# Reordered ScalarE and VectorE start-up: x scaling against first weight rounding, a Gelu table preload, and the place of the gain2 and cvec preparation

A Trainium2 kernel in raw Bass, reviewed for correctness before it was run.

## The reference

~~~python
import jax, jax.numpy as jnp
from jax import lax
import numpy as np
D_MODEL = 1024
BATCH = 1
SEQ = 512
DEPTH = 1
CHUNK = 64
SG_BLOCK = 128
A_WIDTH = 1024
A_GROUPS = 8
A_GROUP_DIM = A_WIDTH // A_GROUPS
B_WIDTH = 1024
B_GROUPS = 8
CONV_WIDTH = 3
D_FF = 4 * D_MODEL
N_BRANCHES = 2
EPS = 1e-6
IN_COLS = 2 * A_WIDTH + 3 * B_WIDTH + N_BRANCHES * D_MODEL
def rmsnorm(x, g):
    xf = x.astype(jnp.float32)
    y = xf * lax.rsqrt(jnp.mean(xf * xf, axis=-1, keepdims=True) + EPS)
    return (y * g.astype(jnp.float32)).astype(x.dtype)
def chunk_mask():
    c = jnp.arange(SG_BLOCK) // CHUNK
    return c[None, :] <= c[:, None]
def spatial_gating(u, v, w_s, b_s):
    bsz, s, _ = v.shape
    vb = v.reshape(bsz, s // SG_BLOCK, SG_BLOCK, A_GROUPS, A_GROUP_DIM)
    w = jnp.where(chunk_mask()[None], w_s, jnp.zeros_like(w_s))
    mixed = jnp.einsum('gij,bnjgc->bnigc', w, vb) + b_s.T[None, None, :, :, None]
    return u * mixed.reshape(bsz, s, A_WIDTH)
def causal_dwconv(z, w):
    s = z.shape[1]
    zp = jnp.pad(z, ((0, 0), (CONV_WIDTH - 1, 0), (0, 0)))
    y = w[0] * zp[:, 0:s]
    for k in range(1, CONV_WIDTH):
        y = y + w[k] * zp[:, k:k + s]
    return y
def first_inputs(seed: int = 0) -> dict:
    key = jax.random.key(seed)
    ks = jax.random.split(key, 16)
    f32 = jnp.float32
    nrm = lambda k, shape, scale: jax.random.normal(k, shape, f32) * scale
    return {
        "x": nrm(ks[0], (BATCH, SEQ, D_MODEL), 1.0),
        "norm_mix_g": 1.0 + nrm(ks[1], (DEPTH, D_MODEL), 0.1),
        "w_in": nrm(ks[2], (DEPTH, D_MODEL, IN_COLS), D_MODEL ** -0.5),
        "b_gate": nrm(ks[3], (DEPTH, N_BRANCHES * D_MODEL), 0.01),
        "norm_v_g": 1.0 + nrm(ks[4], (DEPTH, A_WIDTH), 0.1),
        "w_s": nrm(ks[5], (DEPTH, A_GROUPS, SG_BLOCK, SG_BLOCK), SG_BLOCK ** -0.5),
        "b_s": 1.0 + nrm(ks[6], (DEPTH, A_GROUPS, SG_BLOCK), 0.1),
        "conv_w": nrm(ks[7], (DEPTH, CONV_WIDTH, B_WIDTH), CONV_WIDTH ** -0.5),
        "w_proj_a": nrm(ks[8], (DEPTH, A_WIDTH, D_MODEL), A_WIDTH ** -0.5),
        "w_proj_b": nrm(ks[9], (DEPTH, B_WIDTH, D_MODEL), B_WIDTH ** -0.5),
        "w_out": nrm(ks[10], (DEPTH, D_MODEL, D_MODEL), D_MODEL ** -0.5),
        "norm_ff_g": 1.0 + nrm(ks[11], (DEPTH, D_MODEL), 0.1),
        "w_ff1": nrm(ks[12], (DEPTH, D_MODEL, D_FF), D_MODEL ** -0.5),
        "w_ff2": nrm(ks[13], (DEPTH, D_FF, D_MODEL), D_FF ** -0.5),
        "norm_final_g": 1.0 + nrm(ks[14], (D_MODEL,), 0.1),
    }
def first_block(x, norm_mix_g, w_in, b_gate, norm_v_g, w_s, b_s, conv_w, w_proj_a, w_proj_b,
              w_out, norm_ff_g, w_ff1, w_ff2, norm_final_g):
    split_at = [A_WIDTH, 2 * A_WIDTH, 2 * A_WIDTH + B_WIDTH, 2 * A_WIDTH + 2 * B_WIDTH,
                2 * A_WIDTH + 3 * B_WIDTH, 2 * A_WIDTH + 3 * B_WIDTH + D_MODEL]
    for l in range(DEPTH):
        h = rmsnorm(x, norm_mix_g[l])
        proj = jnp.einsum('bsd,dc->bsc', h, w_in[l])
        u, v, bg, cg, xs, ga, gb = jnp.split(proj, split_at, axis=-1)
        ga = ga + b_gate[l, :D_MODEL]
        gb = gb + b_gate[l, D_MODEL:]
        u = jax.nn.gelu(u, approximate=False)
        v = rmsnorm(jax.nn.gelu(v, approximate=False), norm_v_g[l])
        a = spatial_gating(u, v, w_s[l], b_s[l])
        c = bg * causal_dwconv(cg * xs, conv_w[l])
        m = (jax.nn.sigmoid(ga) * jnp.einsum('bsc,cd->bsd', a, w_proj_a[l])
             + jax.nn.sigmoid(gb) * jnp.einsum('bsc,cd->bsd', c, w_proj_b[l]))
        x = x + jnp.einsum('bsd,de->bse', m, w_out[l])
        hf = rmsnorm(x, norm_ff_g[l])
        z = jax.nn.relu(jnp.einsum('bsd,df->bsf', hf, w_ff1[l]))
        x = x + jnp.einsum('bsf,fd->bsd', z * z, w_ff2[l])
    return rmsnorm(x, norm_final_g)
Q_BLOCK = 128
SB_HEAD_DIM = 64
SB_HEADS = (D_MODEL // 2) // SB_HEAD_DIM
SB_WIDTH = SB_HEADS * SB_HEAD_DIM
GLA_HEADS = 4
GLA_DV = (D_MODEL // 2) // GLA_HEADS
GLA_DK = GLA_DV // 2
GLA_VWIDTH = GLA_HEADS * GLA_DV
GLA_KWIDTH = GLA_HEADS * GLA_DK
GLA_GATE_RANK = 16
GLA_TAU = 16.0
MIX_WIDTH = SB_WIDTH + GLA_VWIDTH
D_FF_2 = 2816
N_MOD = 6
IN_SPLITS = (SB_WIDTH, SB_WIDTH, SB_WIDTH,
             GLA_KWIDTH, GLA_KWIDTH, GLA_VWIDTH,
             GLA_VWIDTH, GLA_GATE_RANK)
IN_WIDTH = sum(IN_SPLITS)
def rms_norm(x, gain):
    xf = x.astype(jnp.float32)
    n = xf * lax.rsqrt(jnp.mean(xf * xf, axis=-1, keepdims=True) + EPS)
    return (n * gain.astype(jnp.float32)).astype(x.dtype)
def modulate(h, shift, scale):
    return h * (1 + scale[:, None, :]) + shift[:, None, :]
def stick_breaking_attention(q, k, v):
    B, S, H, d = q.shape
    q = q.transpose(0, 2, 1, 3)
    k = k.transpose(0, 2, 1, 3)
    v = v.transpose(0, 2, 1, 3)
    scale = d ** -0.5
    outs = []
    for i in range(S // Q_BLOCK):
        start = i * Q_BLOCK
        end = start + Q_BLOCK
        qb = q[:, :, start:end]
        kb = k[:, :, :end]
        vb = v[:, :, :end]
        z = jnp.einsum('bhqd,bhkd->bhqk', qb, kb).astype(jnp.float32) * scale
        t_pos = start + jnp.arange(Q_BLOCK)
        s_pos = jnp.arange(end)
        mask = s_pos[None, :] < t_pos[:, None]
        log_one_minus = jnp.where(mask, jax.nn.log_sigmoid(-z), 0.0)
        shifted = jnp.concatenate(
            [log_one_minus[..., 1:], jnp.zeros_like(log_one_minus[..., :1])], axis=-1)
        between = lax.cumsum(shifted, axis=3, reverse=True)
        weights = jnp.where(mask, jnp.exp(jax.nn.log_sigmoid(z) + between), 0.0)
        outs.append(jnp.einsum('bhqk,bhkd->bhqd', weights.astype(vb.dtype), vb))
    o = jnp.concatenate(outs, axis=2)
    return o.transpose(0, 2, 1, 3).reshape(B, S, H * d)
def gla_chunk_causal(q, k, v, log_alpha):
    B, S, H, dk = q.shape
    dv = v.shape[-1]
    nc = S // CHUNK
    qc = q.reshape(B, nc, CHUNK, H, dk).astype(jnp.float32) * (dk ** -0.5)
    kc = k.reshape(B, nc, CHUNK, H, dk).astype(jnp.float32)
    vc = v.reshape(B, nc, CHUNK, H, dv).astype(jnp.float32)
    la = log_alpha.reshape(B, nc, CHUNK, H, dk).astype(jnp.float32)
    cum = jnp.cumsum(la, axis=2)
    total = cum[:, :, -1]
    k_dec = kc * jnp.exp(total[:, :, None] - cum)
    chunk_kv = jnp.einsum('bnchk,bnchv->nbhkv', k_dec, vc)
    chunk_decay = jnp.exp(total).transpose(1, 0, 2, 3)
    def step(state, inp):
        decay, kv = inp
        state = decay[..., None] * state + kv
        return state, state
    s0 = jnp.zeros((B, H, dk, dv), jnp.float32)
    _, states = lax.scan(step, s0, (chunk_decay, chunk_kv))
    o = jnp.einsum('bnchk,nbhkv->bnchv', qc, states)
    return o.reshape(B, S, H * dv)
def causal_depthwise_conv(u, w, b):
    S = u.shape[1]
    up = jnp.pad(u, ((0, 0), (CONV_WIDTH - 1, 0), (0, 0)))
    out = b
    for j in range(CONV_WIDTH):
        out = out + w[j] * up[:, j:j + S]
    return out
def second_inputs(seed: int = 0) -> dict:
    key = jax.random.key(seed)
    ks = jax.random.split(key, 18)
    def nrm(k, shape, scale):
        return jax.random.normal(k, shape, jnp.float32) * scale
    L, D = DEPTH, D_MODEL
    return {
        "x": nrm(ks[0], (BATCH, SEQ, D), 1.0),
        "c": nrm(ks[1], (BATCH, D), 1.0),
        "w_ada": nrm(ks[2], (L, D, N_MOD * D), 0.5 * D ** -0.5),
        "b_ada": nrm(ks[3], (L, N_MOD * D), 0.01),
        "g_norm1": 1.0 + nrm(ks[4], (L, D), 0.02),
        "w_in": nrm(ks[5], (L, D, IN_WIDTH), D ** -0.5),
        "w_fg2": nrm(ks[6], (L, GLA_GATE_RANK, GLA_KWIDTH), GLA_GATE_RANK ** -0.5),
        "b_fg2": nrm(ks[7], (L, GLA_KWIDTH), 0.1),
        "g_gla_out": 1.0 + nrm(ks[8], (L, GLA_VWIDTH), 0.02),
        "w_out": nrm(ks[9], (L, MIX_WIDTH, D), MIX_WIDTH ** -0.5),
        "g_norm2": 1.0 + nrm(ks[10], (L, D), 0.02),
        "w_up": nrm(ks[11], (L, D, 2 * D_FF_2), D ** -0.5),
        "w_conv": nrm(ks[12], (L, CONV_WIDTH, 2 * D_FF_2), CONV_WIDTH ** -0.5),
        "b_conv": nrm(ks[13], (L, 2 * D_FF_2), 0.01),
        "w_down": nrm(ks[14], (L, D_FF_2, D), D_FF_2 ** -0.5),
        "g_final": 1.0 + nrm(ks[15], (D,), 0.02),
    }
def second_block(x, c, w_ada, b_ada, g_norm1, w_in, w_fg2, b_fg2, g_gla_out, w_out,
              g_norm2, w_up, w_conv, b_conv, w_down, g_final):
    B, S, _ = x.shape
    offsets = np.cumsum(IN_SPLITS)[:-1].tolist()
    for l in range(DEPTH):
        mod = jax.nn.silu(c) @ w_ada[l] + b_ada[l]
        shift1, scale1, gate1, shift2, scale2, gate2 = jnp.split(mod, N_MOD, axis=-1)
        h = modulate(rms_norm(x, g_norm1[l]), shift1, scale1)
        proj = h @ w_in[l]
        sb_q, sb_k, sb_v, gq, gk, gv, gg, gf = jnp.split(proj, offsets, axis=-1)
        o_sb = stick_breaking_attention(
            sb_q.reshape(B, S, SB_HEADS, SB_HEAD_DIM),
            sb_k.reshape(B, S, SB_HEADS, SB_HEAD_DIM),
            sb_v.reshape(B, S, SB_HEADS, SB_HEAD_DIM))
        log_alpha = jax.nn.log_sigmoid(
            (gf @ w_fg2[l] + b_fg2[l]).astype(jnp.float32)) / GLA_TAU
        o_gla = gla_chunk_causal(
            gq.reshape(B, S, GLA_HEADS, GLA_DK),
            gk.reshape(B, S, GLA_HEADS, GLA_DK),
            gv.reshape(B, S, GLA_HEADS, GLA_DV),
            log_alpha.reshape(B, S, GLA_HEADS, GLA_DK))
        oh = o_gla.reshape(B, S, GLA_HEADS, GLA_DV)
        oh = oh * lax.rsqrt(jnp.mean(oh * oh, axis=-1, keepdims=True) + EPS)
        o_gla = (oh.reshape(B, S, GLA_VWIDTH) * g_gla_out[l].astype(jnp.float32)
                 ).astype(x.dtype) * jax.nn.silu(gg)
        mixed = jnp.concatenate([o_sb.astype(x.dtype), o_gla], axis=-1) @ w_out[l]
        x = x + (1 + gate1[:, None, :]) * mixed
        h2 = modulate(rms_norm(x, g_norm2[l]), shift2, scale2)
        u = causal_depthwise_conv(h2 @ w_up[l], w_conv[l], b_conv[l])
        val, gte = jnp.split(u, 2, axis=-1)
        x = x + (1 + gate2[:, None, :]) * ((val * jax.nn.silu(gte)) @ w_down[l])
    return rms_norm(x, g_final)
def setup_inputs(seed=0):
    out = dict(first_inputs(seed))
    for name, value in second_inputs(seed + 1).items():
        if name != "x":
            out[name + "_2"] = value
    return out
def reference(
    x, norm_mix_g, w_in, b_gate, norm_v_g, w_s, b_s, conv_w, w_proj_a, w_proj_b, w_out,
    norm_ff_g, w_ff1, w_ff2, norm_final_g, c_2, w_ada_2, b_ada_2, g_norm1_2, w_in_2, w_fg2_2,
    b_fg2_2, g_gla_out_2, w_out_2, g_norm2_2, w_up_2, w_conv_2, b_conv_2, w_down_2, g_final_2,
):
    x = first_block(
        x, norm_mix_g, w_in, b_gate, norm_v_g, w_s, b_s, conv_w, w_proj_a, w_proj_b, w_out,
        norm_ff_g, w_ff1, w_ff2, norm_final_g,
    )
    return second_block(
        x, c_2, w_ada_2, b_ada_2, g_norm1_2, w_in_2, w_fg2_2, b_fg2_2, g_gla_out_2, w_out_2,
        g_norm2_2, w_up_2, w_conv_2, b_conv_2, w_down_2, g_final_2,
    )
_drawn_inputs = setup_inputs
def setup_inputs(seed=0):
    import zlib
    import numpy as np
    out = dict(_drawn_inputs(seed))
    spreads = {}
    factors = {'b_gate': 8.0,
     'g_norm1_2': 2.686,
     'g_gla_out_2': 6.492,
     'g_norm2_2': 3.897,
     'b_conv_2': 8.0,
     'g_final_2': 2.878}
    for name, (base, spread) in spreads.items():
        noise = np.random.default_rng([zlib.crc32(name.encode()), seed]).standard_normal(out[name].shape)
        drawn = base * np.exp(spread * noise) if base else spread * noise
        out[name] = __import__('jax').numpy.asarray(drawn.astype(out[name].dtype))
    for name, factor in factors.items():
        out[name] = (out[name] * factor).astype(out[name].dtype)
    return out
~~~

## The kernel before

This version passed the check below.

Parts that the change does not touch are left out, as marked.

~~~python
from contextlib import ExitStack
import concourse.bass as bass
from concourse import mybir
P = 128
S = 512
D = 1024
KT = D // P
UNIT = 256
NBLK = S // P
EPS = 1e-6
F2 = 2816
SB_HEADS, SB_DIM = 8, 64
GLA_HEADS, DK, DV, CHUNK = 4, 64, 128, 64
NCH = S // CHUNK
RANK = 16
TAU = 16.0
NMOD = 6
F32 = mybir.dt.float32
F32R = mybir.dt.float32r
BF16 = mybir.dt.bfloat16
ALU = mybir.AluOpType
ACT = mybir.ActivationFunctionType
QUADS = [("v", 2), ("u", 2), ("ga", 2), ("pa", 2), ("cg", 2), ("xs", 2), ("bg", 2), ("gb", 2), ("pb", 2),
         ("out", 2), ("ff", 16), ("w2", 6), ("out2", 2), ("mlp", 12), ("last_up", 3), ("last_down", 2)]
FIRST = {}
for _name, _n in QUADS:
    FIRST[_name] = sum(n for _, n in QUADS[:len(FIRST)])
NQ = sum(n for _, n in QUADS)
OPERANDS = [("x0", 8), ("n1", 8), ("u", 8), ("bg", 8), ("pb", 8), ("n2", 8), ("ff", 32), ("n3", 8), ("gla", 4),
            ("n4", 8), ("mlp", 16), ("last", 6)]
MADE = {}
for _name, _n in OPERANDS:
    MADE[_name] = sum(n for _, n in OPERANDS[:len(MADE)])
VALUES = [(name, n) for name, n in OPERANDS if name not in ("x0", "bg", "n2")] + [("final", 8)]
VALUED = {}
for _name, _n in VALUES:
    VALUED[_name] = sum(n for _, n in VALUES[:len(VALUED)])
C_NMIX, C_BGATE, C_NV, C_CONV, C_NFF, C_C, C_NFIN = 0, 8, 24, 32, 56, 64, 72
C_BADA, C_G1, C_BFG, C_GGLA, C_G2, C_GFIN = 128, 176, 184, 186, 190, 198
C_WCONV, C_BCONV = 256, 388
F2T = 2 * F2 // P
ADA = 3 * P
HEADS_AT_ONCE = 2
PARTS = 4
ITEMS = [[(2, 0), (3, 2 * P)], [(1, 0)], [(0, 0)]]
N_ITEMS = len(ITEMS) * SB_HEADS // HEADS_AT_ONCE
TILE_KINDS = [("v", 4), ("q", 2), ("k", 2), ("gk", 2), ("gv", 4), ("q", 2), ("k", 2), ("gq", 2), ("gg", 4)]
MIX_TILES = []
# ... lines 49 to 51 left out
MIX_TILE = {kind: t for t, kind in enumerate(MIX_TILES)}
Z_BOUND = 40.0
# ... lines 54 to 87 left out
MIXER = mixer_schedule()
# ... lines 89 to 104 left out
VECTOR_MIXER = vector_order()
# ... lines 106 to 110 left out
def build(nc, a, out):
    ctx = ExitStack()
    with ctx:
        def sb(name, cols, dt=F32, parts=P):
            return ctx.enter_context(nc.sbuf_tensor(name, [parts, cols], dt))
        def sem(name):
            return ctx.enter_context(nc.semaphore(name))
        scratch = ExitStack()
        under_hi0 = scratch.enter_context(nc.sbuf_tensor("under_hi0", [P, KT * S], F32))
        under_lo0 = scratch.enter_context(nc.sbuf_tensor("under_lo0", [P, KT * S], F32))
# ... lines 121 to 125 left out
        OP = [(hi0, lo0), (hi1, lo1)]
# ... lines 127 to 156 left out
        before = sb("key_before_query", P)
        epsc = sb("eps", 1)
        def banks(name, n):
            return ctx.enter_context(nc.psum_tensor(name, [P, n * S], F32))[:, :]
# ... lines 161 to 164 left out
        Z = [two_aux, two_banks]
# ... lines 166 to 173 left out
        E = [shared[:, 2 * j * S:2 * (j + 1) * S] for j in range(3)]
# ... lines 175 to 187 left out
        X_BANKS = [aux[3], ps[3], ps[2], aux[2]]
        normed = [yb[:, 2 * S:3 * S], yb[:, 3 * S:4 * S]]
        def tile(buf, n):
            return buf[:, bass.ds(n * S, S)]
        def col(c, n=1):
            return table[:, bass.ds(c, n)]
        gain_loaded, vec_loaded, late_loaded, ws_loaded, small_loaded = (
            sem(n) for n in ("gain_loaded", "vec_loaded", "late_loaded", "ws_loaded", "small_loaded"))
        x_loaded = [sem(f"x_loaded{c}") for c in range(4)]
        consts, masks_begun = sem("consts"), sem("masks_begun")
        rows_turned, table_kept, ws_turned, ws_kept, x_turned, x_kept = (
            sem(n) for n in ("rows_turned", "table_kept", "ws_turned", "ws_kept", "x_turned", "x_kept"))
        c_ready, gain2_done = sem("c_ready"), sem("gain2_done")
        x_sumsq, v_gelu = sem("x_sumsq"), sem("v_gelu")
        raw_landed = [sem(f"raw_landed{j}") for j in range(2)]
# ... lines 203 to 205 left out
        sq_done, sum_added, sq3_done, sum3_added, norm_summed, rms_done, inv_done, norm_spread = (
            sem(n) for n in ("sq_done", "sum_added", "sq3_done", "sum3_added", "norm_summed", "rms_done", "inv_done",
                             "norm_spread"))
        v_turned, v_kept, v_sumsq, v_rms, v_inv, v_normed = (
            sem(n) for n in ("v_turned", "v_kept", "v_sumsq", "v_rms", "v_inv", "v_normed"))
        mixed, mix_biased, tap0, tap1, tap2 = (sem(n) for n in ("mixed", "mix_biased", "tap0", "tap1", "tap2"))
        ada_landed, ada_step, ada_turned, mod_done = (sem(n) for n in ("ada_landed", "ada_step", "ada_turned", "mod_done"))
# ... lines 213 to 227 left out
        F = FIRST
        MIX_Q = F["w2"]
        LAST_K = (F2 - 2 * D) // P
# ... lines 231 to 241 left out
        NORM = {name: n for n, name in enumerate(["n1", "n2", "n3", "between", "n4", "final"])}
        SUM = {name: n for n, name in enumerate(["n2", "between", "n4", "final"])}
# ... lines 244 to 314 left out
        def _(pool):
# ... lines 316 to 329 left out
            pool.memset(neg_one[:, :], -1.0).then_inc(consts, 1)
            pool.memset(epsc[:, :], EPS).then_inc(consts, 1)
            pool.wait_ge(x_loaded[3], 16)
            pool.dma_start(ws_rows.rearrange("p (g j) -> p g j", g=8),
# ... lines 334 to 349 left out
        def _(pe):
# ... lines 351 to 450 left out
            def mix(g):
# ... lines 452 to 454 left out
                if g == 2:
                    pe.wait_ge(ws_kept, 3)
                    pe.wait_ge(table_kept, 3)
                if g >= 4:
                    pe.wait_ge(mix_biased, g - 3)
# ... lines 460 to 464 left out
            pe.wait_ge(vec_loaded, 6 * 16)
            pe.wait_ge(table_kept, 1)
            pe.transpose(aux[0][:, 0:80], vec_rows[0:80, 0:P], ident[0:80, 0:80]).then_inc(rows_turned, 1)
            spread_rms("n1")
            stream(0, (0, 1), 1, made(MADE["x0"]), first=7)
            turn_spatial_weights()
            pe.wait_ge(table_kept, 2)
            for n in range(2, 8):
                stream(n // 4, (n % 4,), 1)
# ... lines 474 to 682 left out
        def _(act):
# ... lines 684 to 686 left out
                if not (isinstance(q, int) and q == 0):
                    act.wait_ge(tile_done, 4 * (q - 1) + k + 1)
                src = raw[k // 2][:, 0:k_tiles * UNIT].rearrange("p (k n) -> p k n", n=UNIT)
                act.activation(w_hi[k][:, 0:k_tiles * P].rearrange("p (k n) -> p k n", n=P),
                               src[:, :, k % 2 * P:(k % 2 + 1) * P], ACT.Copy).then_inc(w_hi_done, 1)
            def round_operand(op, n, src, shift=None):
                if shift is None:
                    act.activation(tile(OP[op][0], n), src, ACT.Copy).then_inc(act_hi, 1)
                else:
                    act.activation(tile(OP[op][0], n), src, ACT.Identity, bias=shift).then_inc(act_hi, 1)
            def square(norm, n, slot):
                act.wait_ge(sum_added, summed(norm, max(n, 1)))
                act.activation(tb(slot), tile(x, n), ACT.Square).then_inc(sq_done, 1)
            def norm(name, op, shift=None, meanwhile=None, preload=True):
                if preload:
                    act.preload_act_table(ACT.Sqrt)
                act.wait_ge(norm_summed, NORM[name])
                act.activation(rms[:, 0:NBLK], aux[0][:, 0:NBLK], ACT.Sqrt,
                               bias=eps_sq if name == "n3" else epsc[:, :]).then_inc(rms_done, 1)
                if meanwhile is not None:
                    meanwhile()
                if op is not None:
                    for n in range(KT):
                        act.wait_ge(value, VALUED[name] + n + 1)
                        round_operand(op, n, tA[n % 2][:, :], None if shift is None else mod[:, shift + n:shift + n + 1])
            vec = vec_rows.rearrange("p (g c) -> p g c", g=4)
            def load_rows(group, row, v, n):
                act.dma_start(vec[row:row + n, group, :], v.rearrange("(r c) -> r c", c=P))\
                   .then_inc(vec_loaded if group == 0 else late_loaded, 16)
            act.dma_start(vec[0:KT, 0, :], a["norm_mix_g"][0].rearrange("(r c) -> r c", c=P)).then_inc(gain_loaded, 16)
            load_rows(0, 8, a["b_gate"][0], 16)
            load_rows(0, 24, a["norm_v_g"][0], 8)
            load_rows(0, 32, a["conv_w"][0].rearrange("k n -> (k n)"), 24)
            load_rows(0, 56, a["norm_ff_g"][0], 8)
            load_rows(0, 64, a["c_2"][0], 8)
            load_rows(0, 72, a["norm_final_g"], 8)
            act.preload_act_table(ACT.Sqrt)
            act.wait_ge(consts, 9)
            act.wait_ge(table_kept, 1)
            def scale_x(d):
                act.wait_ge(x_kept, d + 1)
                act.activation(tile(hi1, d), tile(x, d), ACT.Copy, scale=col(C_NMIX + d)).then_inc(act_hi, 1)
            for d in range(4):
                scale_x(d)
            for k in range(2):
                weights(0, k)
            for d in range(4, KT):
                scale_x(d)
            for b in range(NBLK):
                if b > 0:
                    act.wait_ge(x_sumsq, b)
                act.activation(tB[:, :], gates[:, b * D:(b + 1) * D], ACT.Square,
                               accum_out=stat[:, b:b + 1]).then_inc(x_sumsq, 1)
            act.wait_ge(x_sumsq, NBLK)
            act.activation(rms[:, 0:NBLK], stat[:, 0:NBLK], ACT.Sqrt, bias=epsc[:, :], scale=1.0 / D).then_inc(rms_done, 1)
            for k in (2, 3):
                weights(0, k)
            def keep_rms(name):
                act.wait_ge(norm_spread, NORM[name] + 1)
                act.activation(spread[:, :], aux[1][:, :], ACT.Copy).then_inc(rms_kept, 1)
            keep_rms("n1")
            act.wait_ge(table_kept, 2)
            act.activation(gain2[:, :], col(C_NFIN, KT), ACT.Square).then_inc(gain2_done, 1)
            act.wait_ge(gain2_done, 1)
            act.activation(gain2[:, :], gain2[:, :], ACT.Sqrt, bias=epsc[:, :]).then_inc(gain2_done, 1)
            act.activation(cvec[:, :], col(C_C, KT), ACT.Silu).then_inc(c_ready, 1)
            def round_normed(n):
                act.wait_ge(value, VALUED["n1"] + n + 1)
                round_operand(0, n, normed[n % 2])
            round_normed(0)
            for n in range(8):
                q, k = n // 4, n % 4
                act.wait_ge(bank_read[k], q + 1)
                if n >= 2:
                    act.wait_ge(v_turned, n - 1)
                act.activation(tb(n % 2), tA[n % 2][:, :], ACT.Gelu).then_inc(v_gelu, 1)
                weights(q + 1, k)
                if n == 1:
                    load_rows(1, 0, a["b_ada_2"][0], 48)
                    load_rows(1, 48, a["g_norm1_2"][0], 8)
                    load_rows(1, 56, a["b_fg2_2"][0], 2)
                    load_rows(1, 58, a["g_gla_out_2"][0], 4)
                    load_rows(1, 62, a["g_norm2_2"][0], 8)
                    load_rows(1, 70, a["g_final_2"], 8)
                    w_conv = a["w_conv_2"][0].rearrange("k n -> (k n)")
                    load_rows(2, 0, w_conv[0:P * P], P)
                    load_rows(3, 0, w_conv[P * P:], 3 * F2T - P)
                    load_rows(3, 3 * F2T - P, a["b_conv_2"][0], F2T)
                if n < KT - 1:
                    round_normed(n + 1)
            for n in range(8):
                q, k = F["u"] + n // 4, n % 4
                if n == 1:
                    act.wait_ge(v_kept, 8)
                    for b in range(NBLK):
                        if b > 0:
                            act.wait_ge(v_sumsq, b)
                        act.activation(tB[:, :], kept[:, b * D:(b + 1) * D], ACT.Square,
                                       accum_out=stat[:, b:b + 1]).then_inc(v_sumsq, 1)
                    act.wait_ge(v_sumsq, NBLK)
                    act.activation(stat[:, NBLK:2 * NBLK], stat[:, 0:NBLK], ACT.Sqrt, bias=epsc[:, :],
                                   scale=1.0 / D).then_inc(v_rms, 1)
                act.wait_ge(tile_done, 4 * q + k + 1)
                act.activation(tile(gates, n), ps[k][:, :], ACT.Gelu).then_inc(bank_read[k], 1)
                weights(q + 1, k)
                if n >= 3:
                    act.wait_ge(value, VALUED["u"] + n - 2)
                    round_operand(1, n - 3, tA[(n - 3) % 2][:, :])
            for n in range(5, 8):
                act.wait_ge(value, VALUED["u"] + n + 1)
                round_operand(1, n, tA[n % 2][:, :])
            def phase(name, work, n=2):
                with act.Fori(0, n) as i:
                    for k in range(4):
                        q = F[name] + i
                        act.wait_ge(tile_done, 4 * q + k + 1)
                        work(4 * i + k, q, k)
                        weights(q + 1, k)
            def sigmoid(c0):
                return lambda n, q, k: act.activation(tile(gates, n), ps[k][:, :], ACT.Sigmoid,
                                                      bias=col(c0 + n)).then_inc(bank_read[k], 1)
            def to_operand(op):
                def work(n, q, k):
                    act.wait_ge(bank_read[k], q + 1)
                    round_operand(op, n, tA[k % 2][:, :])
                return work
            def scale_last_tap(n, q, k):
                act.wait_ge(bank_read[k], q + 1)
                act.activation(tile(gates, n), tA[k % 2][:, :], ACT.Copy, scale=col(C_CONV + 2 * KT + n)).then_inc(tap0, 1)
            def projected(n, q, k):
                act.wait_ge(value, VALUED["pb"] + n + 1)
                round_operand(0, n, tA[k % 2][:, :])
            def square_x(name):
                def work(n, q, k):
                    act.wait_ge(bank_read[k], q + 1)
                    act.wait_ge(sum_added, summed(name, n))
                    act.activation(tb(k % 2), tile(x, n), ACT.Square).then_inc(sq_done, 1)
                return work
            def square_and_round_x(n, q, k):
                act.wait_ge(bank_read[k], q + 1)
                act.wait_ge(sum_added, 1 + n)
                act.activation(tb(k % 2), tile(x, n), ACT.Square).then_inc(sq_done, 1)
                act.activation(tile(OP[1][0], n), tile(x, n), ACT.Copy, scale=col(C_NFF + n)).then_inc(act_hi, 1)
            nothing = lambda n, q, k: None
            phase("ga", sigmoid(C_BGATE))
# ... lines 832 to 840 left out
            def first_layer(c):
                with act.Fori(0, 2) as i:
                    for k in range(4):
# ... lines 844 to 847 left out
                        act.wait_ge(bank_read[k], q + 1)
                        act.activation(tA[k % 2][:, :], tb(k % 2), ACT.Square).then_inc(value, 1)
                        act.wait_ge(value, VALUED["ff"] + n + 1)
                        round_operand(0, 4 * i + k, tA[k % 2][:, :])
            def second_layer(c):
                with act.Fori(0, 2) as i:
                    for k in range(4):
                        weights(F["ff"] + 4 * c + 2 + i + 1, k)
            act.wait_ge(gain2_done, 2)
            with act.Fori(0, 3) as c:
                first_layer(c)
                second_layer(c)
            first_layer(3)
            act.preload_act_table(ACT.Sqrt)
            for n in range(KT):
                q, k = F["ff"] + 14 + n // 4, n % 4
                act.wait_ge(bank_read[k], q + 1)
                act.wait_ge(sum3_added, n)
                act.activation(sq3[k % 2], tile(x, n), ACT.Square, scale=gain2[:, n:n + 1]).then_inc(sq3_done, 1)
                act.wait_ge(sum_added, summed("between", n))
                act.activation(tb(k % 2), tile(x, n), ACT.Square).then_inc(sq_done, 1)
                if n < KT - 1:
                    weights(q + 1, k)
# ... lines 871 to 875 left out
            for event in MIXER:
# ... lines 877 to 881 left out
                if kind == "tile":
# ... lines 883 to 893 left out
                    elif what == "q":
                        act.activation(tile(gates, m), src, ACT.Copy, scale=SB_DIM ** -0.5).then_inc(bank_read[k], 1)
                    elif what == "k":
                        act.activation(tile(gates, 4 + m), src, ACT.Copy).then_inc(bank_read[k], 1)
                    elif what == "gq":
                        act.activation(gq[m], src, ACT.Copy, scale=DK ** -0.5).then_inc(bank_read[k], 1)
                    elif what == "gk":
                        act.activation(gk[m], src, ACT.Copy).then_inc(bank_read[k], 1)
# ... lines 902 to 904 left out
                    if what == "gg" and m % 2 == 1:
                        for g in (m - 1, m):
                            act.wait_ge(*mix_slot(("gg", g)))
                        y = yb[:, (m - 1) * S:(m + 1) * S]
                        act.activation(y, y, ACT.Silu).then_inc(gate_done, 1)
                        if m == 1:
                            act.preload_act_table_set("natural_log_exp_and_others")
                elif kind == "fg" and n > 0:
                    p = n - 1
                    act.wait_ge(g_abs, p + 1)
                    act.activation(gate_e[p], gate_e[p], ACT.Exp, scale=-1.0).then_inc(g_exp, 1)
                    act.wait_ge(g_exp, p + 1)
                    act.activation(gate_e[p], gate_e[p], ACT.Ln, bias=one).then_inc(g_log, 1)
                elif kind == "decayed":
                    p = n
                    act.wait_ge(g_rest, p + 1)
                    act.activation(decay[:, p * NCH:(p + 1) * NCH], gate_e[p][:, CHUNK - 1:S:CHUNK], ACT.Exp,
                                   scale=-1.0 / TAU).then_inc(g_dec, 1)
                    act.activation(gate_y[p], gate_y[p], ACT.Exp, scale=-1.0 / TAU).then_inc(g_dec, 1)
                elif kind == "o":
                    act.wait_ge(aux2_filled, AUX2[event] + 1)
                    if n >= 2:
                        act.wait_ge(g_scaled, n - 1)
                    act.activation(tb(n % 2), aux[2][:, :], ACT.Square).then_inc(o_sq, 1)
                elif kind == "ms":
                    act.wait_ge(aux2_filled, AUX2[event] + 1)
                    act.activation(tb(n % 2), aux[2][:, :], ACT.Ln, bias=epsc[:, :]).then_inc(aux2_read, 1)
                    act.wait_ge(aux2_read, AUX2[event] + 1)
                    act.activation(tb(n % 2), tb(n % 2), ACT.Exp, scale=-0.5).then_inc(g_inv, 1)
                elif kind == "gated":
                    act.wait_ge(value, VALUED["gla"] + n + 1)
                    round_operand(0, 4 + n, scaled[n])
                elif kind == "z":
# ... lines 938 to 940 left out
                    act.wait_ge(z_exp, n + 1)
                    act.activation(e, e, ACT.Ln, bias=one).then_inc(z_log, 1)
                elif kind == "tri":
                    pair, which, blocks, width = item(n)
# ... lines 945 to 948 left out
                elif kind == "pv" and n % len(ITEMS) == 2:
                    pair = n // len(ITEMS)
                    act.wait_ge(pv_done, n + 1)
                    act.activation(tile(hi0, pair), aux[3][:, :], ACT.Copy).then_inc(attn_hi, 1)
            act.preload_act_table(ACT.Sqrt)
            for n in range(KT):
                q, k = F["out2"] + n // 4, n % 4
# ... lines 956 to 959 left out
            def up_tile(q, k, val, n, conv_count, silu_count, value_count):
                ct = val if k < 2 else F2T // 2 + val
                act.activation(yb[:, k * S:(k + 1) * S], ps[k][:, :], ACT.Identity, bias=col(C_BCONV + ct),
                               scale=col(C_WCONV + 2 * F2T + ct)).then_inc(tap0, 1)
                return ct
            def up(q, i, c0, value_base, k_next=KT):
                for k in range(4):
# ... lines 967 to 969 left out
                    if k >= 2:
                        act.wait_ge(bank_read[k], q + 1)
                        act.activation(tb(k - 2), yb[:, k * S:(k + 1) * S], ACT.Silu).then_inc(silu_done, 1)
                        act.wait_ge(value, value_base + k - 1)
                        round_operand(0, 2 * i + k - 2, tA[k - 2][:, :])
# ... lines 975 to 980 left out
            for i in range(3):
                up(F["last_up"] + i, i, 2 * KT + 2 * i, VALUED["last"] + 2 * i, LAST_K if i == 2 else KT)
            act.preload_act_table(ACT.Sqrt)
            out_rows = gates[:, :].rearrange("p (b n) -> p b n", b=NBLK)
            def keep_out(n):
# ... lines 986 to 1001 left out
            for b in range(2):
                act.activation(out_rows[:, b, :], out_rows[:, b, :], ACT.Copy,
                               scale=rms[:, NBLK + b:NBLK + b + 1]).then_inc(act_scaled, 1)
        @block.vector
        def _(dve):
# ... lines 1007 to 1017 left out
                    dve.tensor_tensor(lo, src, hi, ALU.subtract).then_inc(operand, 1)
                else:
                    dve.scalar_tensor_tensor(out=lo, in0=src, scalar=shift, in1=hi, op0=ALU.add,
                                             op1=ALU.subtract).then_inc(operand, 1)
                if settle:
                    dve.wait_ge(operand, made_before + 1)
            def clear_sum():
                dve.memset(ssum[:, :], 0.0).then_inc(sum_added, 1)
            def add_square(name, n, slot):
                count = SUM[name]
                dve.wait_ge(sq_done, 8 * count + n + 1)
                dve.wait_ge(sum_added, summed(name, n + 1))
                dve.tensor_tensor(ssum[:, :], ssum[:, :], tb(slot), ALU.add).then_inc(sum_added, 1)
            def invert_rms(name, meanwhile=None):
                dve.wait_ge(rms_done, NORM[name] + 1)
                dve.reciprocal(rms[:, NBLK:2 * NBLK], rms[:, 0:NBLK]).then_inc(inv_done, 1)
                if meanwhile is not None:
                    meanwhile()
                dve.wait_ge(norm_spread, NORM[name] + 1)
            def norm(name, op, gain, shift=None, meanwhile=None):
                invert_rms(name, meanwhile)
                def split(n):
                    rest(op, n, tA[n % 2][:, :], MADE[name] + n, None if shift is None else mod[:, shift + n:shift + n + 1])
                for n in range(KT):
                    if op is None and n >= 2:
                        dve.wait_ge(out_turned, n - 1)
                    dve.scalar_tensor_tensor(out=tA[n % 2][:, :], in0=tile(x, n), scalar=gain(n), in1=aux[1][:, :],
                                             op0=ALU.mult, op1=ALU.mult).then_inc(value, 1)
                    if op is not None and n >= 1:
                        split(n - 1)
                if op is not None:
                    split(KT - 1)
            dve.wait_ge(rows_turned, 1)
            dve.tensor_copy(table[:, 0:KT], aux[1][:, 0:KT]).then_inc(table_kept, 1)
            dve.wait_ge(table_kept, 1)
            def keep_x(d):
                dve.wait_ge(x_turned, d + 1)
                dve.tensor_copy(tile(x, d), X_BANKS[d % 4][:, :]).then_inc(x_kept, 1)
            def split_scaled_x(d):
                dve.wait_ge(act_hi, MADE["x0"] + d + 1)
                dve.scalar_tensor_tensor(out=tile(lo1, d), in0=tile(x, d), scalar=col(C_NMIX + d),
                                         in1=tile(hi1, d).bitcast(F32), op0=ALU.mult, op1=ALU.subtract).then_inc(operand, 1)
            for d in range(4):
                keep_x(d)
                if d >= 1:
                    split_scaled_x(d - 1)
            split_scaled_x(3)
            for k in range(2):
                weights(0, k)
            for d in range(4, KT):
                keep_x(d)
                if d >= 5:
                    split_scaled_x(d - 1)
            split_scaled_x(7)
            dve.wait_ge(rms_done, 1)
            dve.reciprocal(rms[:, NBLK:2 * NBLK], rms[:, 0:NBLK]).then_inc(inv_done, 1)
            for k in (2, 3):
                weights(0, k)
            dve.wait_ge(rows_turned, 2)
            dve.tensor_copy(table[:, KT:80], aux[0][:, KT:80]).then_inc(table_kept, 1)
            def scale_v(n):
                dve.wait_ge(tile_done, n + 1)
                if n == 0:
                    dve.wait_ge(rms_kept, 1)
                if n >= 2:
                    dve.wait_ge(v_gelu, n - 1)
                dve.tensor_tensor(tA[n % 2][:, :], ps[n % 4][:, :], spread[:, :], ALU.mult).then_inc(bank_read[n % 4], 1)
            def make_n1(n):
                dve.scalar_tensor_tensor(out=normed[n % 2], in0=tile(x, n), scalar=col(C_NMIX + n), in1=spread[:, :],
                                         op0=ALU.mult, op1=ALU.mult).then_inc(value, 1)
            for n in range(2):
                scale_v(n)
            dve.wait_ge(ws_turned, 1)
            wv = mixw[:, :].rearrange("p (g i) -> p g i", g=8)
            for g in range(2):
                src = aux[2 + g][:, :].rearrange("p (g i) -> p g i", g=4)
                dve.tensor_copy(wv[:, 4 * g:4 * g + 4, :], src).then_inc(ws_kept, 1)
            dve.wait_ge(ws_kept, 2)
            dve.memset(wv[CHUNK:P, :, 0:CHUNK], 0.0).then_inc(ws_kept, 1)
            def keep_v(n):
                dve.wait_ge(v_turned, n + 1)
                dve.tensor_copy(kept[:, :].rearrange("p (b n) -> p b n", b=NBLK)[:, :, n * P:(n + 1) * P],
                                aux[n % 2][:, :].rearrange("p (b n) -> p b n", b=NBLK)).then_inc(v_kept, 1)
            def mixed_value(g):
                if g == 0:
                    dve.wait_ge(small_loaded, 48)
                dve.wait_ge(mixed, g + 1)
                bias = mixb[:, g * P:(g + 1) * P].unsqueeze(1).to_broadcast([P, NBLK, P])
                dve.scalar_tensor_tensor(out=tA[g % 2][:, :].rearrange("p (b n) -> p b n", b=NBLK),
                                         in0=aux[g % 4][:, :].rearrange("p (b n) -> p b n", b=NBLK),
                                         scalar=col(C_NV + g), in1=bias, op0=ALU.mult, op1=ALU.add).then_inc(mix_biased, 1)
                dve.wait_ge(mix_biased, g + 1)
                dve.wait_ge(bank_read[g % 4], F["u"] + g // 4 + 1)
                dve.tensor_tensor(tA[g % 2][:, :], tA[g % 2][:, :], tile(gates, g), ALU.mult).then_inc(value, 1)
                rest(1, g, tA[g % 2][:, :], MADE["u"] + g)
# ... lines 1113 to 1122 left out
            for n in range(8):
# ... lines 1124 to 1126 left out
                if n == 1:
                    dve.wait_ge(v_rms, 1)
                    dve.reciprocal(stat[:, 2 * NBLK:3 * NBLK], stat[:, NBLK:2 * NBLK]).then_inc(v_inv, 1)
                    dve.wait_ge(v_inv, 1)
# ... lines 1131 to 1134 left out
                if n == 2:
                    dve.wait_ge(rows_turned, 3)
                    dve.tensor_copy(table[:, 128:206], aux[2][:, 128:206])
                    dve.tensor_copy(table[:, 256:432], aux[2][:, 256:432]).then_inc(table_kept, 1)
                if n >= 3:
                    mixed_value(n - 3)
            for g in range(5, 8):
                mixed_value(g)
            dve.wait_ge(table_kept, 3)
            dve.memset(acc[:, :], 0.0).then_inc(ada_step, 1)
            def ada(piece, kts):
# ... lines 1146 to 1148 left out
                for kt in kts:
                    src = ada_raw[:, kt * ADA:(kt + 1) * ADA]
                    if kt == 0:
                        dve.tensor_scalar(acc[:, :], src, cvec[:, kt:kt + 1], None, ALU.mult).then_inc(ada_step, 1)
                    else:
                        dve.wait_ge(ada_step, 1 + KT * piece + kt)
                        dve.scalar_tensor_tensor(out=acc[:, :], in0=src, scalar=cvec[:, kt:kt + 1], in1=acc[:, :],
                                                 op0=ALU.mult, op1=ALU.add).then_inc(ada_step, 1)
            ADA_PART = {1: range(0, 4), 2: range(4, KT)}
# ... lines 1158 to 1183 left out
            def taps(n, q, k):
                z, y = tA[k % 2], gates
                for j, (ready, signal) in enumerate(((tap0, tap1), (tap1, tap2))):
                    dve.wait_ge(ready, n + 1)
                    d = j + 1
                    yv = y[:, bass.ds(n * S + d, S - d)]
                    dve.scalar_tensor_tensor(out=yv, in0=z[:, 0:S - d], scalar=col(C_CONV + (1 - j) * KT + n), in1=yv,
                                             op0=ALU.mult, op1=ALU.add).then_inc(signal, 1)
                dve.wait_ge(tap2, n + 1)
# ... lines 1193 to 1199 left out
            def grow_x(n, q, k):
                dve.tensor_tensor(tile(x, n), tile(x, n), ps[k][:, :], ALU.add).then_inc(bank_read[k], 1)
            dve.wait_ge(c_ready, 1)
            phase("ga", None, piece=0)
            phase("pa", product(lambda n, k: tile(kept, n), lambda n: tile(gates, n)), piece=2)
# ... lines 1205 to 1210 left out
            def split_x(n):
                dve.wait_ge(act_hi, MADE["n2"] + n + 1)
                dve.scalar_tensor_tensor(out=tile(OP[1][1], n), in0=tile(x, n), scalar=col(C_NFF + n),
                                         in1=tile(OP[1][0], n).bitcast(F32), op0=ALU.mult,
                                         op1=ALU.subtract).then_inc(operand, 1)
# ... lines 1216 to 1255 left out
            def modulation():
                dve.wait_ge(ada_turned, 17)
                dve.tensor_tensor(mod[:, :], aux[3][:, 3:3 + NMOD * KT], col(C_BADA, NMOD * KT), ALU.add).then_inc(mod_done, 1)
                dve.wait_ge(mod_done, 1)
                for s, m, g in ((0, 1, C_G1), (1, 4, C_G2)):
                    dve.scalar_tensor_tensor(out=scales[:, s * KT:(s + 1) * KT], in0=mod[:, m * KT:(m + 1) * KT], scalar=1.0,
                                             in1=col(g, KT), op0=ALU.add, op1=ALU.mult).then_inc(mod_done, 1)
                for s, m in ((2, 2), (3, 5)):
                    dve.tensor_scalar(scales[:, s * KT:(s + 1) * KT], mod[:, m * KT:(m + 1) * KT], 1.0, None,
                                      ALU.add).then_inc(mod_done, 1)
                dve.wait_ge(mod_done, 5)
                dve.tensor_tensor(scales[:, 0:KT], scales[:, 0:KT], col(C_NFIN, KT), ALU.mult).then_inc(mod_done, 1)
                dve.wait_ge(mod_done, 6)
            with dve.Fori(0, 3) as c:
# ... lines 1270 to 1286 left out
            def softplus_gate(p, event):
                y, e = gate_y[p], gate_e[p]
                dve.wait_ge(aux2_filled, AUX2[event] + 1)
                dve.tensor_scalar(y, aux[2][:, :], col(C_BFG + p), -1.0, ALU.add, ALU.mult).then_inc(aux2_read, 1)
                dve.wait_ge(aux2_read, AUX2[event] + 1)
                dve.scalar_tensor_tensor(out=e, in0=y, scalar=-1.0, in1=y, op0=ALU.mult, op1=ALU.max).then_inc(g_abs, 1)
# ... lines 1293 to 1304 left out
            for event in VECTOR_MIXER:
# ... lines 1306 to 1310 left out
                if kind == "tile":
# ... lines 1312 to 1314 left out
                    if 2 <= n < 6:
                        for d in range(2 * n - 4, 2 * n - 2):
                            dve.scalar_tensor_tensor(out=tile(x, d), in0=tile(x, d), scalar=col(C_NFIN + d),
                                                     in1=aux[3][:, :], op0=ALU.mult, op1=ALU.mult).then_inc(x_kept, 1)
                    if n == 4:
# ... lines 1320 to 1353 left out
                elif kind == "o":
                    dve.wait_ge(o_sq, n + 1)
                    dve.tensor_scalar(scaled[n], aux[2][:, :], col(C_GGLA + n), None, ALU.mult).then_inc(aux2_read, 1)
                elif kind == "ms":
                    dve.wait_ge(g_inv, n + 1)
# ... lines 1359 to 1412 left out
            def up(q, i, c0, done, made_base, k_next=KT):
                for k in range(4):
                    ct = c0 + k % 2 + (F2T // 2 if k >= 2 else 0)
                    y = yb[:, k * S:(k + 1) * S]
                    dve.wait_ge(tap0, KT + 4 * done + k + 1)
                    dve.scalar_tensor_tensor(out=y[:, 1:S], in0=ps[k][:, 0:S - 1], scalar=col(C_WCONV + F2T + ct),
                                             in1=y[:, 1:S], op0=ALU.mult, op1=ALU.add).then_inc(tap1, 1)
                    dve.wait_ge(tap1, KT + 4 * done + k + 1)
                    dve.scalar_tensor_tensor(out=y[:, 2:S], in0=ps[k][:, 0:S - 2], scalar=col(C_WCONV + ct),
                                             in1=y[:, 2:S], op0=ALU.mult, op1=ALU.add).then_inc(bank_read[k], 1)
                    weights(q + 1, k, k_next)
# ... lines 1424 to 1441 left out
            for i in range(2):
                for k in range(4):
# ... lines 1444 to 1449 left out
                    dve.wait_ge(bank_read[k], q + 1)
                    dve.tensor_scalar(tA[k % 2][:, :], tile(x, n), col(C_GFIN + n), None, ALU.mult).then_inc(value, 1)
                    if i == 0:
                        weights(q + 1, k, LAST_K)
# ... lines 1454 to 1462 left out
INPUTS = ["x", "norm_mix_g", "w_in", "b_gate", "norm_v_g", "w_s", "b_s", "conv_w", "w_proj_a", "w_proj_b", "w_out",
          "norm_ff_g", "w_ff1", "w_ff2", "norm_final_g", "c_2", "w_ada_2", "b_ada_2", "g_norm1_2", "w_in_2", "w_fg2_2", "b_fg2_2",
          "g_gla_out_2", "w_out_2", "g_norm2_2", "w_up_2", "w_conv_2", "b_conv_2", "w_down_2", "g_final_2"]
def kernel(**inputs):
# ... lines 1467 to 1471 left out
    for name in INPUTS:
        array = np.ascontiguousarray(inputs[name])
        arrays[f"in_{name}"] = array
        aps[name] = nc.dram_tensor(f"in_{name}", array.shape, mybir.dt.from_np(array.dtype), kind="ExternalInput").ap()
    out = nc.dram_tensor("out", (1, S, D), F32, kind="ExternalOutput").ap()
# ... lines 1477 to 1480 left out
~~~

## The change

The change shortens the start of the first block. ScalarE and VectorE turn to the first two weight tiles after fewer x tiles, so the first projection can begin sooner. A Gelu table preload follows the x-norm square root. The preparation of `gain2` and `cvec`, which needs Square, Sqrt and Silu, moves out of the path before the v tiles and into the u loop, beside the v-norm square root, because its results are only needed later.

~~~diff
--- before.py
+++ after.py
@@ -725,32 +725,28 @@
             act.wait_ge(table_kept, 1)
             def scale_x(d):
                 act.wait_ge(x_kept, d + 1)
                 act.activation(tile(hi1, d), tile(x, d), ACT.Copy, scale=col(C_NMIX + d)).then_inc(act_hi, 1)
-            for d in range(4):
+            for d in range(2):
                 scale_x(d)
             for k in range(2):
                 weights(0, k)
-            for d in range(4, KT):
+            for d in range(2, KT):
                 scale_x(d)
             for b in range(NBLK):
                 if b > 0:
                     act.wait_ge(x_sumsq, b)
                 act.activation(tB[:, :], gates[:, b * D:(b + 1) * D], ACT.Square,
                                accum_out=stat[:, b:b + 1]).then_inc(x_sumsq, 1)
             act.wait_ge(x_sumsq, NBLK)
             act.activation(rms[:, 0:NBLK], stat[:, 0:NBLK], ACT.Sqrt, bias=epsc[:, :], scale=1.0 / D).then_inc(rms_done, 1)
+            act.preload_act_table(ACT.Gelu)
             for k in (2, 3):
                 weights(0, k)
             def keep_rms(name):
                 act.wait_ge(norm_spread, NORM[name] + 1)
                 act.activation(spread[:, :], aux[1][:, :], ACT.Copy).then_inc(rms_kept, 1)
             keep_rms("n1")
-            act.wait_ge(table_kept, 2)
-            act.activation(gain2[:, :], col(C_NFIN, KT), ACT.Square).then_inc(gain2_done, 1)
-            act.wait_ge(gain2_done, 1)
-            act.activation(gain2[:, :], gain2[:, :], ACT.Sqrt, bias=epsc[:, :]).then_inc(gain2_done, 1)
-            act.activation(cvec[:, :], col(C_C, KT), ACT.Silu).then_inc(c_ready, 1)
             def round_normed(n):
                 act.wait_ge(value, VALUED["n1"] + n + 1)
                 round_operand(0, n, normed[n % 2])
             round_normed(0)
@@ -784,9 +780,14 @@
                         act.activation(tB[:, :], kept[:, b * D:(b + 1) * D], ACT.Square,
                                        accum_out=stat[:, b:b + 1]).then_inc(v_sumsq, 1)
                     act.wait_ge(v_sumsq, NBLK)
                     act.activation(stat[:, NBLK:2 * NBLK], stat[:, 0:NBLK], ACT.Sqrt, bias=epsc[:, :],
-                                   scale=1.0 / D).then_inc(v_rms, 1)
+                                       scale=1.0 / D).then_inc(v_rms, 1)
+                act.wait_ge(table_kept, 2)
+                act.activation(gain2[:, :], col(C_NFIN, KT), ACT.Square).then_inc(gain2_done, 1)
+                act.wait_ge(gain2_done, 1)
+                act.activation(gain2[:, :], gain2[:, :], ACT.Sqrt, bias=epsc[:, :]).then_inc(gain2_done, 1)
+                act.activation(cvec[:, :], col(C_C, KT), ACT.Silu).then_inc(c_ready, 1)
                 act.wait_ge(tile_done, 4 * q + k + 1)
                 act.activation(tile(gates, n), ps[k][:, :], ACT.Gelu).then_inc(bank_read[k], 1)
                 weights(q + 1, k)
                 if n >= 3:
@@ -1056,19 +1057,17 @@
             def split_scaled_x(d):
                 dve.wait_ge(act_hi, MADE["x0"] + d + 1)
                 dve.scalar_tensor_tensor(out=tile(lo1, d), in0=tile(x, d), scalar=col(C_NMIX + d),
                                          in1=tile(hi1, d).bitcast(F32), op0=ALU.mult, op1=ALU.subtract).then_inc(operand, 1)
-            for d in range(4):
+            for d in range(3):
                 keep_x(d)
                 if d >= 1:
                     split_scaled_x(d - 1)
-            split_scaled_x(3)
             for k in range(2):
                 weights(0, k)
-            for d in range(4, KT):
+            for d in range(3, KT):
                 keep_x(d)
-                if d >= 5:
-                    split_scaled_x(d - 1)
+                split_scaled_x(d - 1)
             split_scaled_x(7)
             dve.wait_ge(rms_done, 1)
             dve.reciprocal(rms[:, NBLK:2 * NBLK], rms[:, 0:NBLK]).then_inc(inv_done, 1)
             for k in (2, 3):
~~~

## The check

The check is the build for the chip, then a run in the instruction-level simulator with its race detector on. The run must end, and the outputs must be finite and agree with the reference within bounds. The ways it can end:

A. it passes
B. a data race: two accesses to the same memory (SBUF, PSUM or DRAM) that nothing orders, a PSUM bank conflict among them
C. a semaphore race: a wait that different increments can meet, or an increment or clear that is not ordered with a wait and can change what the wait sees
D. deadlock or hang: instructions wait on each other for ever, whether the build finds the cycle, the simulator stops, or the run times out
E. NaN or inf turns up in an output or on the way
F. wrong values: finite, but they differ from the reference by more than the check allows
G. a read of memory that was never written or still holds another tile's data, or an access out of bounds
H. the build refuses the kernel: no space, an operand or instruction that the hardware rules do not allow, or a check of the builder such as low-precision accumulation
I. the chip stops the program with an error

## The review, before the run

**x scaling and first weights.** ScalarE now runs `scale_x(0..1)`, `weights(0, 0..1)`, then `scale_x(2..7)`. VectorE runs `keep_x(0..2)` with `split_scaled_x(0..1)`, then its weights, then `keep_x(d)` and `split_scaled_x(d - 1)` for d = 3..7, then `split_scaled_x(7)`.
- `scale_x(1)` needs `x_kept` 2, given by `keep_x(1)`.
- `split_scaled_x(1)` needs `act_hi` 2, given before ScalarE turns to weights.
- `split_scaled_x(2)` needs `act_hi` 3, given after ScalarE's weights, which the shown code does not make wait on VectorE for q = 0.
- Each of the eight tiles is kept, scaled and split once and in order, so `x_kept`, `act_hi` and `operand` totals are unchanged. No cycle appears.

**Table preload.** `act.preload_act_table(ACT.Gelu)` touches no tensor. The later Sqrt and Silu cost table switches, not correctness.

**Late consumers.** VectorE waits on `c_ready` only before phase "ga". By then `mixed_value(7)` has waited on `bank_read[3]` for the last u Gelu, which follows the last `cvec` write on ScalarE. `gain2` is read as a scale much later, with many waits between. `table_kept` 2 is given before VectorE's v work, so the new wait at u trip 0 cannot block.

**gain2 block: the least trusted place.** The five new lines stand at the indentation of the `for n in range(8)` body, not inside `if n == 1:`. They run eight times, while their semaphore thresholds are constants written for one run.
- Trip 0: the Square brings `gain2_done` to 1, `act.wait_ge(gain2_done, 1)` truly waits for it, and the in-place Sqrt brings it to 2. This is correct.
- Trip 1: the preceding `act.wait_ge(v_sumsq, NBLK)` waits on ScalarE's own later work, so trip 0's writes are complete. The Square then rewrites `gain2`. The count is already 2, so `act.wait_ge(gain2_done, 1)` passes at once. The Sqrt reads and rewrites `gain2` with nothing ordering it after that Square. The needed threshold is 2n + 1 = 3.
- Trips 2..7: the same read-after-write is open. On trips 2 and 3 the new Square also overwrites `gain2` with no wait that covers the previous trip's Sqrt. On those two trips `cvec` is rewritten without a wait that covers its previous write. The waits between, such as those on `tile_done` and `table_kept`, do not cover those ScalarE writes.

Program order on one engine does not close this. The Trainium skill's VectorE page records stale same-engine reads without a semaphore, including a ScalarE accumulator output used as the next op's `scale`. The kernel itself follows that rule: `act.wait_ge(x_sumsq, b)` guards successive writes of `tB`, `act.wait_ge(g_exp, p + 1)` guards the Ln after the Exp, and the original block had a wait between Square and Sqrt.

**Semaphore race.** All `gain2_done` increments come from ScalarE in program order, and so do those of `c_ready`. Waiting below the current count is deterministic. The fault is that the wait orders the wrong write, so a report on the memory accesses is likelier.

**Values.** Each trip recomputes `gain2` from `col(C_NFIN, KT)`, so in-order simulation would yield the same numbers. Nothing here is unwritten, out of bounds or short of space.

Chances: A 6%, B 83%, C 6%, D 2%, E 0.5%, F 1%, G 0.5%, H 0.5%, I 0.5%.

Forecast: B

## The result

The version failed with a data race.

~~~text
RaceCondition: Single-core race (core 0)
READ(gain_of_two_norms) without proper synchronization with prior op WRITE(gain_of_two_norms) which is Activation instruction #69, but this READ is only synchronized with Activation instructions through #67.
Prior Instruction I-5492 : ACT Activation wait:S[table_kept]>=2 out=[dt.float32@gain_of_two_norms_set:[[8, 128], [1, 8]]] in=[dt.float32@vector_table_set+72:[[512, 128], [1, 8]], 0, 1, 0] func=ActivationFunctionType.Square  update:S[gain2_done]++1
Current Instruction I-5494 : ACT Activation wait:S[gain2_done]>=1 out=[dt.float32@gain_of_two_norms_set:[[8, 128], [1, 8]]] in=[dt.float32@gain_of_two_norms_set:[[8, 128], [1, 8]], dt.float32@eps_set:[[1, 128], [1, 1]], 1, 0] func=ActivationFunctionType.Sqrt  update:S[gain2_done]++1
~~~

## The repair

A later version passed the same check. Against the failing version:

~~~diff
--- before.py
+++ after.py
@@ -776,23 +776,23 @@
                     act.wait_ge(v_kept, 8)
                     for b in range(NBLK):
                         if b > 0:
                             act.wait_ge(v_sumsq, b)
                         act.activation(tB[:, :], kept[:, b * D:(b + 1) * D], ACT.Square,
                                        accum_out=stat[:, b:b + 1]).then_inc(v_sumsq, 1)
                     act.wait_ge(v_sumsq, NBLK)
                     act.activation(stat[:, NBLK:2 * NBLK], stat[:, 0:NBLK], ACT.Sqrt, bias=epsc[:, :],
                                        scale=1.0 / D).then_inc(v_rms, 1)
-                act.wait_ge(table_kept, 2)
-                act.activation(gain2[:, :], col(C_NFIN, KT), ACT.Square).then_inc(gain2_done, 1)
-                act.wait_ge(gain2_done, 1)
-                act.activation(gain2[:, :], gain2[:, :], ACT.Sqrt, bias=epsc[:, :]).then_inc(gain2_done, 1)
-                act.activation(cvec[:, :], col(C_C, KT), ACT.Silu).then_inc(c_ready, 1)
+                    act.wait_ge(table_kept, 2)
+                    act.activation(gain2[:, :], col(C_NFIN, KT), ACT.Square).then_inc(gain2_done, 1)
+                    act.wait_ge(gain2_done, 1)
+                    act.activation(gain2[:, :], gain2[:, :], ACT.Sqrt, bias=epsc[:, :]).then_inc(gain2_done, 1)
+                    act.activation(cvec[:, :], col(C_C, KT), ACT.Silu).then_inc(c_ready, 1)
                 act.wait_ge(tile_done, 4 * q + k + 1)
                 act.activation(tile(gates, n), ps[k][:, :], ACT.Gelu).then_inc(bank_read[k], 1)
                 weights(q + 1, k)
                 if n >= 3:
                     act.wait_ge(value, VALUED["u"] + n - 2)
                     round_operand(1, n - 3, tA[(n - 3) % 2][:, :])
             for n in range(5, 8):
                 act.wait_ge(value, VALUED["u"] + n + 1)
                 round_operand(1, n, tA[n % 2][:, :])
~~~

## Why

The change moves five ScalarE lines that prepare `gain2` and `cvec` into the u loop. They stand at the indentation of the body of `for n in range(8)`, outside `if n == 1:`, so they run on each of the eight trips. Before the change they ran once.

The wait between the two `gain2` instructions has a constant threshold: `act.wait_ge(gain2_done, 1)`. Each trip adds two increments to `gain2_done`.
- Trip 0: the Square raises the count from 0 to 1, so the wait orders the Sqrt after it. The Sqrt raises the count to 2.
- Trip 1: the count is 2 when the new Square is issued. The wait for 1 is already met, so nothing holds the in-place Sqrt until that Square has written `gain2`. A wait for 3 would have been needed.

The tool's message fits trip 1. The count below takes ScalarE's activations and the DMAs it issues, and leaves out waits and table preloads.

| Part of ScalarE's program | Instructions | Running count |
|---|---|---|
| Opening loads (`norm_mix_g` and six `load_rows`) | 7 | 7 |
| `scale_x`, first weights, `x_sumsq`, Sqrt, `keep_rms`, `round_normed(0)` | 8 + 4 + 4 + 1 + 1 + 1 = 19 | 26 |
| v loop: 8 Gelu, 8 weights, 7 roundings, 9 loads | 32 | 58 |
| u trip 0: Square, Sqrt, Silu, Gelu, weights | 5 | 63 |
| u trip 1: four `v_sumsq` Squares | 4 | 67 |
| u trip 1: `v_rms` Sqrt | 1 | 68 |
| u trip 1: Square into `gain2` | 1 | 69 |

This gives both of the tool's numbers. The prior write is #69, the Square with `wait:S[table_kept]>=2`. The reader is "only synchronized with Activation instructions through #67", the last instruction covered by `act.wait_ge(v_sumsq, NBLK)`. The Sqrt's own `wait:S[gain2_done]>=1` adds nothing, because trip 0 had already met it.

The repair indents the same five lines into `if n == 1:`. They then run once, the Square takes `gain2_done` from 0 to 1, and the wait for 1 can be met by that Square alone. This is a cure: the ordering is real again, and seven needless repetitions are gone. The later `act.wait_ge(gain2_done, 2)` before the ff phase again means that the Sqrt has finished. VectorE's `dve.wait_ge(c_ready, 1)` again means that the only write of `cvec` has finished.

The other edits are not involved. The smaller first group of `scale_x`, the moved `split_scaled_x` calls, `act.preload_act_table(ACT.Gelu)` and the deeper indentation of `scale=1.0 / D).then_inc(v_rms, 1)` all remain in the version that passed.

The message shown names one race only. Whether trips 2 to 7 would each have been reported, and whether the output of the failing version would have been wrong, is not run. The runs also do not show whether the reordering saves time.

## On a chip

Harm is possible: a Sqrt that reads before its Square has landed would take the root of the previous trip's result, and if that happened on trip 7, whose result is the one kept, `gain2` would be wrong where it scales `sq3`; a stale result of an earlier trip is recomputed from `col(C_NFIN, KT)` by the next. The Trainium skill's VectorE page records stale reads between same-engine neighbours without a semaphore, among them a ScalarE accumulator output used as the next op's `scale`; this exact pair, a ScalarE output read as the next activation's input, is not among those measurements. Whether a table load between the two would hide it in practice is not shown.

## The review in hindsight

The review was right in letter and in place. The deciding step was to read the indentation, see that the five lines belong to the loop body, and carry the semaphore value from trip to trip: "The count is already 2, so `act.wait_ge(gain2_done, 1)` passes at once." That names the Square and the Sqrt of the tool's message. It also named `act.wait_ge(v_sumsq, NBLK)` as the wait that covers trip 0's writes, which agrees with the report that the read is synchronised through #67.

It separated B from C soundly: all increments of `gain2_done` come from one engine in order, so the wait is deterministic and merely orders the wrong write. Its claims about trips 2 to 7 go beyond what the run shows, because the message shown names one race; nothing in the run contradicts them.

## What to carry to other kernels

When lines that signal and wait on a semaphore move into a loop, work out the count at the start of the second trip: unless the semaphore is lowered in between, a constant threshold that was exact for one run is already met from then on. In Python, compare the indentation of moved lines with the `if` they were meant to join, since one level decides between once and every trip. Program order on ScalarE does not replace the wait: an in-place pair such as Square then Sqrt on one buffer needs an explicit drain between the two, or a wait that cannot be met until the present trip's write has completed.
